# A change to a kernel

A Trainium2 kernel in Tile. Each change is traced through the code before it is run; then its result is given, and at the end why.

## The inputs

From the reference program:

~~~python
D_MODEL = 1024
BATCH = 1
SEQ = 256
DEPTH = 2
HEAD_DIM = 64
ATTN_HEADS = 8
ATTN_WIDTH = ATTN_HEADS * HEAD_DIM
GLA_HEADS = 4
GLA_DK = 64
GLA_DV = 128
GLA_K_WIDTH = GLA_HEADS * GLA_DK
GLA_V_WIDTH = GLA_HEADS * GLA_DV
GLA_GATE_RANK = 16
GLA_TAU = 16.0
GLA_CHUNK = 64
MIX_WIDTH = ATTN_WIDTH + GLA_V_WIDTH
IN_WIDTH = 3 * ATTN_WIDTH + 2 * GLA_K_WIDTH + 2 * GLA_V_WIDTH + GLA_GATE_RANK
D_FF = -(-8 * D_MODEL // (3 * 256)) * 256
ROPE_THETA = 500000.0
ROPE_DIM = HEAD_DIM // 4
DILATED_PATTERNS = ((128, 1), (512, 4), (2048, 16))
N_PATTERNS = len(DILATED_PATTERNS)
N_KEYS = DILATED_PATTERNS[0][0] // DILATED_PATTERNS[0][1] + 1
Q_BLOCK = 128
RMS_EPS = 1e-6
F32 = jnp.float32
DEPTH_2 = 1
N_HEADS_FOX = 8
N_HEADS_MOBA = 8
FOX_WIDTH = N_HEADS_FOX * HEAD_DIM
MOBA_WIDTH = N_HEADS_MOBA * HEAD_DIM
MIX_WIDTH_2 = FOX_WIDTH + MOBA_WIDTH
IN_WIDTH_2 = 3 * FOX_WIDTH + 3 * MOBA_WIDTH + N_HEADS_FOX
MOBA_BLOCK = 256
MOBA_TOPK = 3
MOBA_Q_CHUNK = 64
TOP_K = 4
def setup_inputs(seed=0):
    out = dict(first_inputs(seed))
    for name, value in second_inputs(seed + 1).items():
        if name != "x":
            out[name + "_2"] = value
    return out
def setup_inputs(seed=0):
    import zlib
    import numpy as np
    out = dict(_drawn_inputs(seed))
    spreads = {}
    factors = {'b_ada_2': 4.525,
     'g_pre_mix_2': 6.004,
     'g_post_mix_2': 5.861,
     'b_forget_2': 8.0,
     'rel_bias_2': 3.91,
     'g_pre_ffn_2': 2.726,
     'g_post_ffn_2': 8.0,
     'b_router_2': 6.478,
     'b_gate_up_2': 8.0,
     'b_down_2': 52.876}
    for name, (base, spread) in spreads.items():
        noise = np.random.default_rng([zlib.crc32(name.encode()), seed]).standard_normal(out[name].shape)
        drawn = base * np.exp(spread * noise) if base else spread * noise
        out[name] = jnp.asarray(drawn.astype(out[name].dtype))
    for name, factor in factors.items():
        out[name] = (out[name] * factor).astype(out[name].dtype)
    return out
~~~

## The kernel

This version passes the check below. Parts that the changes do not touch are left out, as marked.

~~~python
import math
from contextlib import ExitStack, contextmanager
import numpy as np
import concourse.bass as bass
import concourse.tile as tile
from concourse import mybir
F32 = mybir.dt.float32
BF16 = mybir.dt.bfloat16
F32R = mybir.dt.float32r
I32 = mybir.dt.int32
U32 = mybir.dt.uint32
AF = mybir.ActivationFunctionType
# ... lines 13 to 16 left out
P = 128
T = 256
D = 1024
KC = D // P
DFF = 2816
NF = DFF // P
NE = 32
NEG = -1e30
EPS = 1e-6
LEVELS = (128, 64, 32, 16, 8, 4, 2)
AHEAD = 2
# ... lines 28 to 34 stand in the diff
NCST = C_CAU + T
C_IOTA = P
def constants():
    c = np.zeros((P, NCST), np.float32)
    p = np.arange(P)
    half = 8
    inv = (np.float32(500000.0) ** (-(np.arange(half, dtype=np.float32) * np.float32(2.0)) / np.float32(16))).astype(np.float32)
    for t in range(2):
        ang = (p + P * t).astype(np.float32)[:, None] * inv[None, :]
        c[:, C_ROPE + 16 * t: C_ROPE + 16 * t + 8] = np.cos(ang)
        c[:, C_ROPE + 16 * t + 8: C_ROPE + 16 * t + 16] = np.sin(ang)
    dist = P + p[:, None] - np.arange(T)[None, :]
    mult = ((dist >= 0) & (dist <= 128)).astype(np.int64)
# ... lines 48 to 58 left out
    for i, n in enumerate(LEVELS):
# ... lines 60 to 64 left out
        same = (u // n) == (t // n)
# ... lines 66 to 81 left out
def kernel_body(ctx, tc, I, out, stop=None, dbg=None):
    nc = tc.nc
    V, S, G, TE = nc.vector, nc.scalar, nc.gpsimd, nc.tensor
    cpool = ctx.enter_context(tc.tile_pool(name="cpool", bufs=1))
    xpool = ctx.enter_context(tc.tile_pool(name="xpool", bufs=1))
    spool = ctx.enter_context(tc.tile_pool(name="spool", bufs=4))
# ... lines 88 to 92 left out
    order = {}
    def nm(s):
        uid[0] += 1
        return f"{s}_{uid[0]}"
    def ps():
        return psum.tile([P, 512], F32, tag="ps", name=nm("ps"))
    def wtile():
        return ring.tile([P, 2048], F32, tag="w", name=nm("w"))
    def small(n, tag, dtype=F32, bufs=4):
        return spool.tile([P, n], dtype, tag=tag, name=nm(tag), bufs=bufs)
    h = cpool.tile([P, 2, D], F32, tag="h", name="h")
    nc.sync.dma_start(h[:, 0, :], I["x"][0:P, :])
    idio = cpool.tile([P, 2 * P], F32, name="idio")
    nc.scalar.dma_start(idio, I["idio"])
    ident = idio[:, :P]
    mhalf = cpool.tile([P, 4], F32, name="mhalf")
    G.memset(mhalf, -0.5)
# ... lines 110 to 116 stand in the diff
    lastd = dram.tile([1, D], F32, name="lastd")
    homed = dram.tile([2, P, D], F32, name="homed")
    cumd = dram.tile([8, T], F32, name="cumd")
    def rstd_from(ss, width):
        n = ss.shape[1]
        r = small(4, "rstd")
        G.tensor_scalar(out=r[:, :n], in0=ss, scalar1=1.0 / width, scalar2=EPS, op0=ALU.mult, op1=ALU.add)
        G.tensor_tensor(out=r[:, :n], in0=r[:, :n], in1=mhalf[:, :n], op=ALU.pow)
        return r
    def square_sum(src, dst, scale=1.0):
        S.activation(jpool.tile([P, 512], BF16, tag="junk", name=nm("junk"))[:, :src.shape[1]], src, AF.Square, scale=scale, accum_out=dst)
    def rstd_row(halves, junk=None):
        ss, r = small(2, "ss"), small(4, "rstd")
        for i, a in enumerate(halves):
            if junk is None:
                square_sum(a, ss[:, i:i + 1], 1.0 / 32.0)
            else:
                S.activation(junk(), a, AF.Square, scale=1.0 / 32.0, accum_out=ss[:, i:i + 1])
        G.tensor_scalar(out=r[:, :1], in0=ss[:, 0:1], scalar1=ss[:, 1:2], scalar2=EPS, op0=ALU.add, op1=ALU.add)
        G.tensor_tensor(out=r[:, :1], in0=r[:, :1], in1=mhalf[:, :1], op=ALU.pow)
        return r
    def gain(row, queue=nc.scalar):
        g = npool.tile([P, D], F32, tag="gain", name=nm("gain"), bufs=3)
# ... lines 140 to 143 left out
    def normed(t, gn, dst=None, shift=None):
        xn = dst if dst is not None else npool.tile([P, D], F32, tag="xn", name=nm("xn"), bufs=3)
        if shift is not None:
            for a, b, g in zip(halves(xn), halves(h[:, t, :]), halves(gn)):
                V.tensor_tensor(out=a, in0=b, in1=g, op=ALU.mult)
        if gn is first_gain:
            ss = small(1, "ss1")
            S.activation(npool.tile([P, D], BF16, tag="mod", name=nm("junk")), h[:, t, :], AF.Square, accum_out=ss)
            r = rstd_from(ss, D)
        else:
            r = rstd_row(halves(h[:, t, :]))
        for i, a in enumerate(halves(xn)):
            if shift is not None:
                V.scalar_tensor_tensor(a, a, r[:, 0:1], halves(shift)[i], ALU.mult, ALU.add)
            else:
                order[V] = V.scalar_tensor_tensor(a, halves(h[:, t, :])[i], r[:, 0:1], halves(gn)[i], ALU.mult, ALU.mult)
        return xn
    class Split:
        def __init__(self, hi, lo):
            self.hi, self.lo = hi, lo
        def h(self, kc, tok=slice(0, T)):
            return self.hi[kc // 4][:, kc % 4, tok]
        def l(self, kc, tok=slice(0, T)):
            return self.lo[kc // 4][:, kc % 4, tok]
        def fill(self, src, groups, tok):
            for i, g in enumerate(groups):
                q = ps()
                for j in range(4):
                    TE.transpose(q[:, j * P:(j + 1) * P], src[:, (4 * i + j) * P:(4 * i + j + 1) * P], ident)
                qv = q.rearrange("p (a b) -> p a b", a=4)
                hv = self.hi[g][:, :, tok]
                order[S] = S.copy(hv, qv)
                order[V] = V.tensor_tensor(out=self.lo[g][:, :, tok], in0=qv, in1=hv.bitcast(F32), op=ALU.subtract)
# ... lines 177 to 180 left out
    def post_norm(t, banks, gp):
        r = rstd_row(banks)
        mg = npool.tile([P, D], F32, tag="xn", name=nm("mg"), bufs=3)
        for a, b, g in zip(halves(mg), banks, halves(gp)):
            V.tensor_tensor(out=a, in0=b, in1=g, op=ALU.mult)
        for a, b in zip(halves(h[:, t, :]), halves(mg)):
            V.scalar_tensor_tensor(a, b, r[:, 0:1], a, ALU.mult, ALU.add)
    class Piece:
        def __init__(self, raw, store=None):
            self.raw, self.store, self.w = raw, store, None
        def split(self):
            if self.w is None:
                if self.store is not None:
# ... lines 194 to 206 left out
        TE.matmul(o, lhsT=ah, rhs=bh, start=first, stop=False)
        TE.matmul(o, lhsT=al, rhs=bh, start=False, stop=False)
        order[TE] = TE.matmul(o, lhsT=ah, rhs=bl, start=False, stop=last)
# ... lines 210 to 225 left out
    def mm_tok(o, x, piece, k0, nk, ks, t):
        wh, wl = piece.split()
        for k in range(2):
            kc = k0 + k
# ... lines 230 to 233 left out
        for kc in range(KC):
# ... lines 235 to 237 left out
        for _ in range(n):
# ... lines 239 to 247 left out
    class First:
# ... lines 249 to 252 left out
        def load(self, parts=1):
            self.pieces = [load_tok(w, c, 0, parts) + load_tok(w, c, 4, parts) for w, c in self.at]
# ... lines 255 to 266 left out
        def run(self, x, stores, late, done):
# ... lines 268 to 274 left out
            for t in range(2):
                o = [ps(), ps()]
                for b, pieces in zip(o, self.pieces):
                    for i, p in enumerate(pieces):
                        mm_tok(b, x, p, 2 * i, KC, (0, KC - 1), t)
                    if then is not None:
# ... lines 281 to 286 left out
    def gemm_feat(w, c0, x, evac, todo):
        for i in range(2):
            for j, p in enumerate(load_feat(w, c0 + 256 * i)):
# ... lines 290 to 293 left out
    class Out:
# ... lines 295 to 297 left out
        def load(self, g):
            return [(half, 4 * g + 2 * i, p) for half in range(2) for i, p in enumerate(load_tok(self.w, half * 512, 4 * g))]
        def front(self, x, todo):
            self.banks = [[ps(), ps()] for _ in range(2)]
            for half, k0, p in self.load(0):
# ... lines 303 to 305 left out
            self.back = self.load(1)
        def rear(self, x, t, ready=None):
            for i, (half, k0, p) in enumerate(self.back):
                mm_tok(self.banks[t][half], x, p, k0, KC, (0, KC - 1), t)
                if i == 1 and ready is not None:
                    ready()
    def attention(qT, kbd, v1, bias, dst):
        sa, sb, sc = [], [], []
        for u in range(4):
# ... lines 315 to 317 left out
            def scores(t=t, h0=h0, nk=nk, st=st):
                s = st["s"] = mix.tile([P, 4, T], F32, tag="s", name=nm("s"), bufs=2)
                for pr in range(2):
# ... lines 321 to 324 left out
                    V.tensor_tensor(out=s[:, 2 * pr:2 * pr + 2, :nk], in0=qv, in1=bias(t, h0 + 2 * pr, 2), op=ALU.add)
# ... lines 326 to 329 left out
                for j in range(4):
                    S.activation(s[:, j, :nk], s[:, j, :nk], AF.Exp, bias=nmx[:, j:j + 1])
            def transposes(t=t, st=st):
                s = st["s"]
                pT = st["pT"] = mix.tile([P, 2, 4, P], F32, tag="pT", name=nm("pT"), bufs=2)
                for kt in range(t + 1):
                    q = ps()
                    for j in range(4):
                        TE.transpose(q[:, j * P:(j + 1) * P], s[:, j, kt * P:(kt + 1) * P], ident)
                    (V.tensor_copy if kt else S.copy)(pT[:, kt].rearrange("p a b -> p (a b)"), q)
# ... lines 340 to 349 left out
            sa.append(scores)
            sb.append(transposes)
            sc.append(values)
        return sa, sb, sc
    def qk_transpose(src, t, dst, diag, scale):
        q = ps()
        for b in range(4):
            TE.transpose(q[:, b * P:(b + 1) * P], src[:, b * P:(b + 1) * P], ident)
        qv = q.rearrange("p (b k) -> p b k", b=4)
        if diag:
            for a in range(2):
                rows = slice(64 * a, 64 * a + 64)
                (V.tensor_copy if a else S.copy)(dst[rows, :, a, toks(t)], qv[rows])
        else:
            S.activation(dst[:, :, toks(t)], qv, AF.Copy, scale=scale)
# ... lines 365 to 372 stand in the diff
        V.tensor_tensor(out=v[:, :, 0, :], in0=a[:, :, 0, :], in1=b[:, :, 1, :], op=ALU.subtract)
        V.tensor_tensor(out=v[:, :, 1, :], in0=a[:, :, 1, :], in1=b[:, :, 0, :], op=ALU.add)
    def log_sigmoid(dst, z, shape, post):
        e = mix.tile(shape, F32, tag="pT", name=nm("lse"), bufs=2)
        V.scalar_tensor_tensor(e, z, -1.0, z, ALU.mult, ALU.min)
        S.activation(e, e, AF.Exp)
        S.activation(e, e, AF.Ln, bias=1.0)
        V.scalar_tensor_tensor(e, z, 0.0, e, ALU.min, ALU.subtract)
        V.tensor_scalar_mul(dst, e, post)
    ada = {"at": 0, "m": None}
    def ada_step():
# ... lines 384 to 394 left out
        for k in range(4):
            w, c = r[:, k * 512:(k + 1) * 512], cond[:, 4 * half + k:4 * half + k + 1]
            if half + k:
                V.scalar_tensor_tensor(m, w, c, m, ALU.mult, ALU.add)
            else:
                V.tensor_scalar(out=m, in0=w, scalar1=c, scalar2=None, op0=ALU.mult)
        if half:
# ... lines 402 to 405 left out
            if i == 5:
                q = ps()
                TE.transpose(q[0:24, :P], col, ident)
                V.tensor_tensor(out=row, in0=row, in1=q[0:24, :P], op=ALU.add)
                nc.scalar.dma_start(modd.rearrange("a (b f) -> (a b) f", f=P)[4 * g - 20:4 * g + 4], row)
    def mod_row(part, tag="xn", bufs=3):
        g = npool.tile([P, D], F32, tag=tag, name=nm("mod"), bufs=bufs)
        nc.scalar.dma_start(g, modd[part].partition_broadcast(P))
        return g
    def mixer1(lay, x, start, late, done, ready, gains):
        w = I["w_in"][lay]
        todo = []
        def tile_(shape, tag, bufs=1, dtype=F32):
            return mix.tile(shape, dtype, tag=tag, name=nm(tag), bufs=bufs)
        def f32r(tag, bufs=1, n=1024):
# ... lines 421 to 426 left out
        G.memset(kbd, 0.0)
        def rotated(o, t):
            a = tile_([P, 512], "s", 2)
            S.copy(a, o)
# ... lines 431 to 435 left out
        todo.append(start.run(x, [lambda: (f32r("big", 4), f32r("big", 4))] * 2 + [lambda: (f32r("pT", 2), f32r("pT", 2)), lambda: (f32r("A"), f32r("sr"))], late, first))
# ... lines 437 to 440 left out
        G.memset(v1[:, :, :, 64:65], 1.0)
        att = tile_([P, 2, 512], "att")
        def bias(t, h0, n):
            b = cst[:, C_DIL + (P if t == 0 else 0):C_DIL + T]
            return b.unsqueeze(1).to_broadcast([P, n, (t + 1) * P])
        sa, sb, sc = attention(qT, kbd, v1, bias, att)
        todo += [sa[0], sa[1]]
        o = gemm_tok(w, 1024, x, todo)
        for t in range(2):
            S.copy(v1[:, t, :, :64], o[t].rearrange("p (a d) -> p a d", a=8))
# ... lines 451 to 454 left out
        S.copy(lowT, low)
        G.memset(lowT[32:33, :], 1.0)
        G.memset(wg, 0.0)
# ... lines 458 to 460 left out
        gl = tile_([P, 2, T], "gl", 1, F32R)
# ... lines 462 to 590 left out
    def ffn1(lay, x, start, late, done, ready):
# ... lines 592 to 603 left out
        for b in range(2, NF // 2):
            ws = [load_feat(I[name][lay], b * 256) for name in ("w_gate", "w_up")]
# ... lines 606 to 641 left out
        order = list(range(NF - 4, NF)) + list(range(NF - 8, NF - 4))
# ... lines 643 to 649 left out
    with ExitStack() as cx:
# ... lines 651 to 654 left out
            return Split(two(xpool.tile([P, KC, T], F32R, tag="xh", name=nm("xh"))), two(xpool.tile([P, KC, T], F32R, tag="xl", name=nm("xl"))))
# ... lines 656 to 667 left out
        def early():
# ... lines 669 to 671 left out
            rb = mix.tile([P, 8], F32, tag="kx", name="rb", bufs=2)
# ... lines 673 to 699 left out
        for lay in range(2):
# ... lines 701 to 707 left out
            nxt = xT()
            done = finish(lambda g=g: g["post"], lambda g=g: g["pre"], None, nxt)
            with tc.tile_pool(name="mix", bufs=1, side="right", reuse_waits="tile") as mix:
# ... lines 711 to 724 left out
            nxt = xT()
            done = finish(lambda g=g: g["post"], lambda g=g: g["pre"], (lambda g=g: g["shift"]) if lay else None, nxt)
            with tc.tile_pool(name="ffn", bufs=1, side="right", reuse_waits="tile") as ffn:
# ... lines 728 to 731 left out
        def mixer2(x, start, late, done):
            w = I["w_in_2"]
            todo = []
            def tile_(shape, tag, bufs=1, dtype=F32):
                return mix.tile(shape, dtype, tag=tag, name=nm(tag), bufs=bufs)
# ... lines 737 to 787 left out
            ba, bb, bc = attention(qT_b, kbd_b, v1_b, bias_b, att[1])
# ... lines 789 to 806 left out
            def rear():
# ... lines 808 to 818 left out
                rest = done(1, end.banks[1])
# ... lines 820 to 842 left out
        def late_mix(late=late):
# ... lines 844 to 847 left out
            V.scalar_tensor_tensor(g["pre"], mod_row(4), 1.0, g["pre"], ALU.add, ALU.mult)
# ... lines 849 to 853 left out
            G.tensor_tensor(out=gf[:, 0:8], in0=gf[:, 0:8], in1=gf[:, 8:16], op=ALU.mult)
# ... lines 855 to 859 left out
        xm = xpool.tile([P, 2, D], F32, tag="xh", name="xm")
        xf = xpool.tile([P, KC, T], F32, tag="xl", name="xf")
        def shifted_bias():
            rc, q = g["router"], ps()
            for kc in range(KC):
                TE.matmul(q[:, :NE], lhsT=g["gf"][:, 16 + kc:17 + kc].to_broadcast([P, P]), rhs=rc[:, kc * NE:(kc + 1) * NE], start=kc == 0, stop=kc == KC - 1)
            b = rc[:, KC * NE:KC * NE + NE]
            V.tensor_tensor(out=b, in0=b, in1=q[:, :NE], op=ALU.add)
        def done(t, banks):
# ... lines 869 to 871 left out
            mg = npool.tile([P, D], F32, tag="xn", name=nm("mg"), bufs=3)
            ht, xt = halves(h[:, t, :]), halves(xm[:, t, :])
            for a, b, c in zip(halves(mg), banks, halves(g["post"])):
                order["mg"] = V.tensor_tensor(out=a, in0=b, in1=c, op=ALU.mult)
            def rest():
                for i, a in enumerate(halves(mg)):
                    V.scalar_tensor_tensor(ht[i], a, r[:, 0:1], ht[i], ALU.mult, ALU.add)
                    V.tensor_tensor(out=xt[i], in0=ht[i], in1=halves(g["pre"])[i], op=ALU.mult)
                g.setdefault("r", []).append(rstd_row(ht))
            return rest
        def columns(t):
            for c in range(0, KC, 4):
                q = ps()
                for j in range(4):
                    TE.transpose(q[:, j * P:(j + 1) * P], xm[:, t, (c + j) * P:(c + j + 1) * P], ident)
                S.copy(xf[:, c:c + 4, toks(t)], q.rearrange("p (a b) -> p a b", a=4))
        def rows(t):
            for a, b in zip(halves(xm[:, t, :]), halves(g["shift"])):
                V.scalar_tensor_tensor(a, a, g["r"][t][:, 0:1], b, ALU.mult, ALU.add)
        iot = idio[:, C_IOTA:C_IOTA + NE]
        def logits(t):
            if t == 0:
                rw = g["rw"] = npool.tile([P, 512], F32, tag="xn", name="rw", bufs=3)
                G.memset(rw[:, :P], 1.0)
                g["xt"] = [ps() for _ in range(2)]
                g["lg"] = []
            q = ps()
            for kc in range(KC):
                order[TE] = TE.matmul(q[:, :NE], lhsT=xf[:, kc, t * P:(t + 1) * P], rhs=g["router"][:, kc * NE:(kc + 1) * NE], start=kc == 0, stop=kc == KC - 1)
            g["lg"].append(q)
        def route(t):
            rw, q, br = g["rw"], g["lg"][t], g["router"][:, KC * NE:KC * NE + NE]
            sel, lg, ex = (rw[:, P + NE * (3 * t + i):P + NE * (3 * t + i + 1)] for i in range(3))
            V.scalar_tensor_tensor(lg, q[:, :NE], g["r"][t][:, 0:1], br, ALU.mult, ALU.add)
            top = spool.tile([P, 8], F32, tag="top", name=nm("top"), bufs=1)
            V.max(top, lg)
            ntop = spool.tile([P, 1], F32, tag="ntop", name=nm("ntop"), bufs=2)
            V.tensor_scalar_mul(ntop, top[:, 0:1], -1.0)
            eg = spool.tile([P, 4], F32, tag="eg", name=nm("eg"), bufs=1)
            se = spool.tile([P, 1], F32, tag="se", name=nm("se"), bufs=2)
            S.activation(eg, top[:, 0:4], AF.Exp, bias=ntop[:, 0:1], accum_out=se)
            S.activation(ex, lg, AF.Exp, bias=ntop[:, 0:1])
            ix = spool.tile([P, 8], U32, tag="ix", name=nm("ix"), bufs=1)
            V.max_index(ix, top, lg)
            ixf = spool.tile([P, 8], F32, tag="ixf", name=nm("ixf"), bufs=1)
            V.tensor_scalar_add(ixf, ix, 1.0)
            V.tensor_scalar(out=sel, in0=iot, scalar1=ixf[:, 0:1], scalar2=None, op0=ALU.is_equal)
            for j in range(1, 4):
                V.scalar_tensor_tensor(sel, iot, ixf[:, j:j + 1], sel, ALU.is_equal, ALU.add)
            g.setdefault("gates", []).append((ex, se, sel))
        def gates(t):
            ex, se, sel = g["gates"][t]
            V.reciprocal(se, se)
            V.scalar_tensor_tensor(gate[:, t, :], ex, se[:, 0:1], sel, ALU.mult, ALU.mult)
        def onehot(dst, slot0, pm, g=None):
            order[V] = V.tensor_scalar(out=dst, in0=idio[:, C_IOTA + slot0:C_IOTA + slot0 + dst.shape[1]], scalar1=pm, scalar2=g, op0=ALU.is_equal,
                            op1=ALU.bypass if g is None else ALU.mult)
# ... lines 929 to 939 stand in the diff
            ones = rw[:, :P]
            sel = [rw[:, P + 3 * NE * i:P + 3 * NE * i + NE] for i in range(2)]
            q = ps()
            if t:
                TE.matmul(q[:, :NE], lhsT=ones, rhs=sel[0], start=True, stop=False)
            TE.matmul(q[:, :NE], lhsT=tri, rhs=sel[t], start=t == 0, stop=True)
            V.scalar_tensor_tensor(posm[:, t, :], q[:, :NE], 1.0, sel[t], ALU.add, ALU.mult)
            if t:
                q = ps()
                for i in range(2):
                    TE.matmul(q[:, :NE], lhsT=ones, rhs=sel[i], start=i == 0, stop=i == 1)
                V.tensor_copy(cnt[:, :NE], q[:, :NE])
                V.tensor_reduce(out=cnt[:, NE:NE + 1], in_=q[:, :NE], axis=AX.X, op=ALU.max)
        mixb = cx.enter_context(tc.tile_pool(name="mixb", bufs=1))
        with tc.tile_pool(name="mix", bufs=1, side="right", reuse_waits="tile") as mix:
# ... lines 955 to 957 left out
        def etile():
            i = RING2[turn[0] % len(RING2)]
# ... lines 960 to 962 left out
            if i == HOME:
                return cpool.tile([P, 2048], F32, tag="h", name=nm("w2"))
            return (ring2 if i < 8 else ring3).tile([P, 2048], F32, tag=f"w{i}", name=nm("w2"))
        class Expert:
            def __init__(self, up, down, split=False, queue=nc.sync):
                self.up, self.down, self.ws, self.wd, self.split, self.queue = up, down, [], [], split, queue
            def load(self, n):
                for _ in range(n):
                    r = etile()
                    if len(self.ws) < KC:
                        self.queue.dma_start(r, self.up(len(self.ws)))
                        self.ws.append(r)
                    else:
                        k = len(self.wd)
                        if self.split and k == KC // 2 - 1:
                            for i in range(2):
                                self.queue.dma_start(r[:, i * D:(i + 1) * D], self.down(k).rearrange("(p k) f -> p k f", k=2)[:, i])
                        else:
                            self.queue.dma_start(r.rearrange("p (k f) -> p k f", k=2), self.down(k).rearrange("(p k) f -> p k f", k=2))
                        self.wd.append(r)
            def rest(self):
                self.load(KC + KC // 2 - len(self.ws) - len(self.wd))
        def expert(e):
            return Expert(lambda kc: I["w_gate_up"][e, kc * P:(kc + 1) * P, :], lambda b: I["w_down_2"][e, b * 256:(b + 1) * 256, :], e == NE - 1)
        first = expert(0)
        first.load(EARLY)
        rear()
        if stop == "mix2":
            return dump(h)
    with ExitStack() as cx:
        mo = cx.enter_context(tc.tile_pool(name="mo", bufs=2, reuse_waits="tile"))
        for t in range(2):
            nc.scalar.dma_start(homed[t], h[:, t, :])
        bb = mo.tile([P, 2, 512], F32R, name="bb", bufs=1)
        now = mo.tile([P, 6, NE], F32, name="now", bufs=1)
        qe = mo.tile([P, 2, NE], F32, name="qe", bufs=1)
# ... lines 999 to 1009 stand in the diff
            for kc in kcs:
                for b in range(2):
                    for a in range(2):
# ... lines 1013 to 1018 stand in the diff
            for b in range(2):
                TE.matmul(banks[b], lhsT=pick.rearrange("p a n -> p (a n)"), rhs=bb[:, b, :], start=False, stop=False)
# ... lines 1021 to 1033 stand in the diff
            for i in range(4):
                TE.transpose(q[:, i * P:(i + 1) * P], av[:, i // 2, i % 2, :], ident)
            aT = mo2.tile([P, 4, P], F32, tag="aT", name=nm("aT"), bufs=1)
            S.copy(aT.rearrange("p a b -> p (a b)"), q)
            qs = [ps(), ps()]
            at = [slice(64 * (b ^ j), 64 * (b ^ j) + 64) for b in range(2)]
            for f in range(KC):
                for b, q in enumerate(qs):
                    c0 = (f % 2) * D + b * 512
                    TE.matmul(q[at[b], :], lhsT=aT[:, f % 4, 64 * (f // 4):64 * (f // 4) + 64], rhs=wd[f // 2][:, c0:c0 + 512], start=f == 0, stop=f == KC - 1)
            for b, q in enumerate(qs):
                S.copy(y[0][at[b], b, :], q[at[b], :])
                V.tensor_tensor(out=y[1][at[b], b, :], in0=q[at[b], :], in1=y[0][at[b], b, :].bitcast(F32), op=ALU.subtract)
        def places():
# ... lines 1048 to 1054 stand in the diff
            return pT
# ... lines 1056 to 1062 stand in the diff
                    copy(gs[64 * i:64 * i + 64, j:j + 1], q[64 * j:64 * j + 64, j:j + 1])
            return gs
        def turned(pT, pg):
            n = pg.shape[2]
            q = ps()
            for t in range(2):
                TE.transpose(q[0:n, t * P:(t + 1) * P], pg[:, t, :], ident)
            S.copy(pT[0:n, :], q[0:n, :T])
        def sums(q, pT, y, t, b, first):
            for i in range(2):
                TE.matmul(q, lhsT=pT[:, b, toks(t)], rhs=y[i][:, b, :], start=first and i == 0, stop=i == 1)
        def combine(pT, y):
            for t in range(2):
                for b, a in enumerate(halves(acc[:, t, :])):
                    q = ps()
                    sums(q, pT, y, t, b, True)
                    V.tensor_tensor(out=a, in0=a, in1=q, op=ALU.add)
        def carry(banks, again=False):
            for t in range(2):
                for a, q in zip(halves(acc[:, t, :]), banks[t]):
                    if again:
                        TE.matmul(q, lhsT=ident, rhs=a, start=False, stop=True)
                    TE.matmul(q, lhsT=ident, rhs=a, start=True, stop=False)
        def extra_xt(slot0, pm):
            op = mo.tile([P, 2, 32], F32R, tag="opos", name=nm("opos"), bufs=1)
            for t in range(2):
                onehot(op[:, t, :], slot0, pm(t))
            xt = mo2.tile([P, KC, 32], F32, tag="aT", name=nm("oxt"), bufs=1)
            q = ps()
            for kc in range(KC):
                for t in range(2):
                    for i, part in enumerate((xmh, xml)):
                        TE.matmul(q[:, 32 * kc:32 * kc + 32], lhsT=part[:, t, kc * P:(kc + 1) * P], rhs=op[:, t, :], start=t + i == 0, stop=t + i == 2)
            S.copy(xt.rearrange("p k n -> p (k n)"), q[:, :KC * 32])
            return xt
        def extra_in(a, xt, sel, ws):
            banks = [ps()[:, :256] for _ in range(2)]
            for b in range(2):
                for i in range(4):
                    TE.matmul(banks[b][32 * i:32 * i + 32, :], lhsT=sel(i // 2).to_broadcast([P, 32]),
                              rhs=bb[:, b, 256 * (i % 2):256 * (i % 2) + 256].bitcast(F32), start=True, stop=False)
            for kc in range(KC):
                for b in range(2):
                    for i in range(4):
                        c0 = b * D + 256 * i
                        TE.matmul(banks[b][32 * i:32 * i + 32, :], lhsT=xt[:, kc, :], rhs=ws[kc][:, c0:c0 + 256], start=False, stop=kc == KC - 1)
            act(a, banks)
        def combine4(pT, y):
            for t in range(2):
                for i in range(4):
                    q, r, a = ps()[:, :256], slice(32 * i, 32 * i + 32), acc[:, t, 256 * i:256 * i + 256]
                    TE.matmul(q, lhsT=pT[r, toks(t)], rhs=y[r, :], start=True, stop=True)
                    V.tensor_tensor(out=a, in0=a, in1=q, op=ALU.add)
        def copies4(v):
            return v.unsqueeze(1).to_broadcast([P, 4, 32])
        def extra_out(a, slot0, pm, gt, wd):
            pg = mo2.tile([P, 512], F32, tag="g", name=nm("opg"), bufs=1)[:, :256].rearrange("p (a b) -> p a b", a=2)
            for t in range(2):
                V.tensor_scalar(out=pg[:, t, :].rearrange("p (a b) -> p a b", a=4), in0=copies4(idio[:, C_IOTA + slot0:C_IOTA + slot0 + 32]),
                                scalar1=pm(t), scalar2=gt(t), op0=ALU.is_equal, op1=ALU.mult)
            q = ps()
            for j in range(2):
                TE.transpose(q[:, j * P:(j + 1) * P], a.rearrange("p (n k) -> p k n", k=2)[:, j, :], ident)
            aT = mo2.tile([P, 4, P], F32, tag="aT", name=nm("oaT"), bufs=1)
            aT, oy = aT[:, :2, :], aT[:, 2:, :].rearrange("p a b -> p (a b)")
            S.copy(aT.rearrange("p a b -> p (a b)"), q[:, :256])
            oT = mo2.tile([P, T], F32, tag="oT", name=nm("oT"), bufs=1)
            turned(oT, pg)
            q = ps()[:, :256]
            for f in range(KC):
                for i in range(4):
                    c0 = (f % 2) * D + 256 * i
# ... lines 1135 to 1160 stand in the diff
            with tc.If(most > P):
                V.tensor_scalar_add(now[:, 0:2, :], posm, -128.0)
                V.tensor_copy(now[:, 2:4, :], gate)
                V.tensor_copy(now[:, 4:6, :], qe)
                with tc.For_i(0, NE, 1) as ei:
                    w = Expert(lambda kc: I["w_gate_up"][bass.ds(ei, 1), kc * P:(kc + 1) * P, :].rearrange("o p f -> (o p) f"),
# ... lines 1167 to 1224 stand in the diff
                    ahead = places(), slot_gates(e + 1)
                if j == 0:
                    if last is not None:
                        combine(*last)
                    if e == NE // 2:
                        g4, bd = [mo.tile([P, 2, 512], F32, tag=tag, name=nm(tag), bufs=1) for tag in ("yh", "yl")]
                        g4, bd = g4[:, :, :P], bd[:, 0, :256]
                        gT = mo2.tile([P, T], F32, tag="oT", name="gT", bufs=1)
                        nc.scalar.dma_start(bd, I["b_down"])
                        for t in range(2):
                            G.tensor_copy(g4[:, t, :].rearrange("p (a b) -> p a b", a=4), copies4(gate[:, t, :]))
                        turned(gT, g4)
                        combine4(gT, bd)
                    y = [mo.tile([P, 2, 512], F32R, tag=tag, name=nm(tag), bufs=1) for tag in ("yh", "yl")]
                if e + 1 == NE:
                    fin = [[psum.tile([P, 512], F32, tag="g1", name=nm("fin")) for _ in range(2)] for _ in range(2)]
                    carry(fin)
            g2(a, w.wd, y, j)
            with tc.If(n > 64):
                extra_out(more[0], 64, pm, gt, w.wd)
                with tc.If(n > 96):
# ... lines 1246 to 1256 stand in the diff
        for t in range(2):
            for b, q in enumerate(fin[t]):
                sums(q, *last, t, b, False)
            r.append(rstd_row(fin[t], lambda: mo2.tile([P, 512], F32, tag="g", name=nm("junk"), bufs=1)))
            for a, q, g in zip(halves(acc[:, t, :]), fin[t], halves(gp2)):
                V.tensor_tensor(out=a, in0=q, in1=g, op=ALU.mult)
        for t in range(2):
            for a, b, o in zip(halves(acc[:, t, :]), halves(home[:, t, :]), halves(out[t * P:(t + 1) * P, :])):
                V.scalar_tensor_tensor(b, a, r[t][:, 0:1], b, ALU.mult, ALU.add)
                nc.sync.dma_start(o, b)
def quarters(b):
    return b.reshape(b.shape[0], 4, -1).transpose(1, 0, 2).reshape(4 * b.shape[0], -1)
def layout(inputs):
    a = {k: np.ascontiguousarray(v) for k, v in inputs.items()}
    return {
# ... lines 1272 to 1279 left out
        "w_gate_up": a["w_gate_up_2"][0], "b_gate_up": quarters(a["b_gate_up_2"][0]), "w_down_2": a["w_down_2"][0], "b_down": quarters(a["b_down_2"][0]),
    }
_OUTS = [((T, D), "float32")]
def kernel(**inputs):
# ... lines 1284 to 1291 left out
    out = nc.dram_tensor("out_0_dram", (T, D), F32, kind="ExternalOutput").ap()
# ... lines 1293 to 1296 left out
    return r.results[0]["out_0_dram"].reshape(1, T, D)
~~~

## The check

Each version is built for the chip and then run in the instruction-level simulator with its race detector on. The run must end, and the outputs must be finite and agree with the reference within bounds. A version can fail by a data race, a semaphore race, a deadlock, NaN or inf, wrong values, a read of memory that it has not written, or a refusal by the build. The simulator fills memory that was never written with NaN and refuses most reads of bytes that still belong to an earlier tile. Tile gives a tile its slot at its first write; tiles of one tag take their slots in the order in which the code first writes them, while other ready work may be reordered; a deadlock over slots is found when the kernel is built. The race detector takes semaphore waits and drains, with what follows from them, as order. Queue order serves between TensorE's matmuls and transposes, except in the row-tile case below; on another engine it does not order a compute instruction's write after an earlier compute instruction's read, whatever the distance. It also counts as data races, when nothing orders them, two engines on one PSUM bank and 32-partition quadrant, reads included; two matmuls from different row tiles of one tiling mode into one bank and quadrant; and two Pool instructions in which different Q7 cores both read or both write the same 16 partitions, the cores being counted from each operand's start partition. A wait on an engine's compute instruction covers its earlier compute instructions. Most reads of SBUF or PSUM bytes last written under another tensor's name are refused, padding included.

## Change 1, to the kernel above

~~~diff
--- before.py
+++ after.py
@@ -28,7 +28,6 @@
 HOME = 99
 RING2 = (-1, 0, 1, -1, 2, 3, 4, 5, 6, 7, -1, -1, 8, 9, 10, 11, 12, HOME)
 EARLY = 10
-MANY = 30
 C_ROPE = 0
 C_DIL = C_ROPE + 32
 C_CAU = C_DIL + T
@@ -110,7 +109,7 @@
     gate = cpool.tile([P, 2, NE], F32, name="gate")
     posm = cpool.tile([P, 2, NE], F32, name="posm")
     cnt = cpool.tile([P, NE + 1], I32, name="cnt")
-    pos = cpool.tile([P, 2, P], F32R, name="pos")
+    pos = cpool.tile([P, 2, 2 * P], F32R, name="pos")
     posf = pos.bitcast(F32)
     toep = dram.tile([P, 8, 384], F32, name="toep")
     modd = dram.tile([6, D], F32, name="modd")
@@ -365,8 +364,8 @@
     def rope(src, t):
         v = src.rearrange("p (a c) -> p a c", a=8)[:, :, :16].rearrange("p a (b c) -> p a b c", b=2)
         cs = cst[:, C_ROPE + 16 * t:C_ROPE + 16 * t + 16]
-        a = spool.tile([P, 8, 2, 8], F32, tag="ropea", name=nm("ra"), bufs=1)
-        b = spool.tile([P, 8, 2, 8], F32, tag="ropeb", name=nm("rb"), bufs=1)
+        a = mix.tile([P, 8, 2, 8], F32, tag="ropea", name=nm("ra"), bufs=1)
+        b = mix.tile([P, 8, 2, 8], F32, tag="ropeb", name=nm("rb"), bufs=1)
         ab = [P, 8, 2, 8]
         V.tensor_tensor(out=a, in0=v, in1=cs[:, 0:8].unsqueeze(1).unsqueeze(1).to_broadcast(ab), op=ALU.mult)
         V.tensor_tensor(out=b, in0=v, in1=cs[:, 8:16].unsqueeze(1).unsqueeze(1).to_broadcast(ab), op=ALU.mult)
@@ -929,11 +928,12 @@
         def spread(e, ts=(0, 1)):
             for j in range(2):
                 for t in ts:
-                    onehot(pos[:, t, 64 * j:64 * j + 64], 0, posm[:, t, e + j:e + j + 1])
+                    for i in range(2 if e else 1):
+                        onehot(pos[:, t, P * i + 64 * j:P * i + 64 * j + 64], 64 * i, posm[:, t, e + j:e + j + 1])
         def first_up(ts=(0, 1), kcs=range(KC)):
             for kc in kcs:
                 for t in ts:
-                    TE.matmul(g["xt"][kc // 4][:, P * (kc % 4):P * (kc % 4) + P], lhsT=xm[:, t, kc * P:(kc + 1) * P], rhs=posf[:, t, :],
+                    TE.matmul(g["xt"][kc // 4][:, P * (kc % 4):P * (kc % 4) + P], lhsT=xm[:, t, kc * P:(kc + 1) * P], rhs=posf[:, t, :P],
                               start=kc % 4 + t == 0, stop=kc % 4 + t == 4)
         def slots(t):
             rw, tri = g["rw"], g["router"][:, KC * NE + NE:]
@@ -999,11 +999,6 @@
         xmh = mo.tile([P, 2, D], F32R, name="xmh", bufs=1)
         xml = xpool.tile([P, 2, D], F32R, tag="xl", name="xml")
         mo2 = cx.enter_context(tc.tile_pool(name="mo2", bufs=2, reuse_waits="tile"))
-        ball = mo.tile([P, 2, 512], F32, tag="yh", name="ball", bufs=1)
-        for i in range(2):
-            nc.sync.dma_start(ball[64 * i:64 * i + 64], I["b_gate_up"].rearrange("(b r) f -> r b f", b=2))
-        S.copy(bb, ball)
-        V.tensor_sub(bb[64:], ball[64:], bb[64:].bitcast(F32))
         V.tensor_tensor(out=qe.rearrange("p a e -> p (a e)"), in0=ident[:, :64], in1=ident[:, 64:], op=ALU.add)
         ring3 = cx.enter_context(tc.tile_pool(name="ring3", bufs=1, reuse_waits="tile"))
         def g1(banks, xt, ws, kcs):
@@ -1013,6 +1008,12 @@
                         c0 = b * D + a * 512
                         order[TE] = TE.matmul(banks[b][64 * a:64 * a + 64, :], lhsT=xt[:, kc, :], rhs=ws[kc][:, c0:c0 + 512], start=kc == 0, stop=kc == KC - 1)
         ARMS = [mybir.EngineType.PE, mybir.EngineType.Activation, mybir.EngineType.DVE]
+        def load_bias():
+            ball = mo.tile([P, 2, 512], F32, tag="yh", name="ball", bufs=1)
+            for i in range(2):
+                nc.sync.dma_start(ball[64 * i:64 * i + 64], I["b_gate_up"].rearrange("(b r) f -> r b f", b=2))
+            S.copy(bb, ball)
+            V.tensor_sub(bb[64:], ball[64:], bb[64:].bitcast(F32))
         def bias(banks, e):
             pick = mo.tile([P, 2, 64], F32R, tag="pick", name=nm("pick"), bufs=1)
             order[G] = G.tensor_copy(pick, qe[:, :, e:e + 1].to_broadcast([P, 2, 64]))
@@ -1021,13 +1022,13 @@
         def act(a, banks, gs=None):
             gl, ln = banks
             V.tensor_scalar(out=a, in0=gl, scalar1=7.0, scalar2=None, op0=ALU.min)
-            S.activation(gl, a, AF.Sigmoid, scale=1.702)
+            order[S] = S.activation(gl, a, AF.Sigmoid, scale=1.702)
             V.tensor_scalar(out=ln, in0=ln, scalar1=7.0, scalar2=-7.0, op0=ALU.min, op1=ALU.max)
             if gs is None:
                 V.tensor_tensor(out=a, in0=a, in1=gl, op=ALU.mult)
             else:
                 V.scalar_tensor_tensor(a, a, gs, gl, ALU.mult, ALU.mult)
-            V.scalar_tensor_tensor(a, ln, 1.0, a, ALU.add, ALU.mult)
+            order[V] = V.scalar_tensor_tensor(a, ln, 1.0, a, ALU.add, ALU.mult)
         def g2(a, wd, y, j):
             q = ps()
             av = a.rearrange("p (b n k) -> p b k n", b=2, k=2)
@@ -1048,7 +1049,7 @@
             pT = mo2.tile([P, 2, T], F32R, tag="pT", name=nm("pT"), bufs=2)
             q = ps()
             for t in range(2):
-                TE.transpose(q[:, t * P:(t + 1) * P], posf[:, t, :], ident)
+                TE.transpose(q[:, t * P:(t + 1) * P], posf[:, t, :P], ident)
             S.copy(pT[:, 0, :], q[:, :T])
             S.copy(pT[0:64, 1, :], q[64:128, :T])
             V.tensor_copy(pT[64:128, 1, :], q[0:64, :T])
@@ -1056,7 +1057,7 @@
         def slot_gates(e):
             q = ps()
             for t in range(2):
-                TE.matmul(q[:, 0:2], lhsT=posf[:, t, :], rhs=gate[:, t, e:e + 2], start=t == 0, stop=t == 1)
+                TE.matmul(q[:, 0:2], lhsT=posf[:, t, :P], rhs=gate[:, t, e:e + 2], start=t == 0, stop=t == 1)
             gs = mo2.tile([P, 2], F32, tag="gs", name=nm("gs"), bufs=2)
             for j in range(2):
                 for i, copy in enumerate((S.copy, V.tensor_copy)):
@@ -1135,26 +1136,35 @@
                     TE.matmul(q[32 * i:32 * i + 32, :], lhsT=aT[:, f % 2, 32 * (f // 2):32 * (f // 2) + 32], rhs=wd[f // 2][:, c0:c0 + 256], start=f == 0, stop=f == KC - 1)
             S.copy(oy, q)
             combine4(oT, oy)
-        def gathered(banks):
-            xt = mo.tile([P, KC, P], F32, tag="xt", name=nm("xt"), bufs=1)
+        def pick_up(banks=None):
+            n = 2 if banks is None else 4
+            if banks is None:
+                banks = [ps() for _ in range(4)]
+                for kc in range(KC):
+                    for t in range(2):
+                        for i, part in enumerate((xmh, xml)):
+                            TE.matmul(banks[kc // 2][:, T * (kc % 2):T * (kc % 2) + T], lhsT=part[:, t, kc * P:(kc + 1) * P], rhs=pos[:, t, :],
+                                      start=kc % 2 + t + i == 0, stop=kc % 2 + t + i == 3)
+            x = mo.tile([P, KC, T], F32, tag="xt", name=nm("xt"), bufs=1)
             for i, q in enumerate(banks):
-                order.setdefault("up", []).append((V.tensor_copy if i % 2 else S.copy)(xt[:, 4 * i:4 * i + 4, :].rearrange("p a b -> p (a b)"), q))
-            return xt
-        def pick_up():
-            banks = [ps() for _ in range(2)]
-            for kc in range(KC):
-                for t in range(2):
-                    for i, part in enumerate((xmh, xml)):
-                        TE.matmul(banks[kc // 4][:, P * (kc % 4):P * (kc % 4) + P], lhsT=part[:, t, kc * P:(kc + 1) * P], rhs=pos[:, t, :],
-                                  start=kc % 4 + t + i == 0, stop=kc % 4 + t + i == 5)
-            return gathered(banks)
+                (V.tensor_copy if i % 2 else S.copy)(x[:, n * i:n * i + n, :512 // n], q.rearrange("p (a b) -> p a b", a=n))
+            return x
         def begin(e, w):
             banks = [psum.tile([P, 512], F32, tag="g1", name=nm("g1")) for _ in range(2)]
             xe = xt[:, :, 64 * (e % 2):64 * (e % 2) + 64]
             g1(banks, xe, w.ws, range(AHEAD))
-            bias(banks, e)
-            return w, banks, xe
-        def many():
+            if e:
+                bias(banks, e)
+            return w, banks, xe, xt[:, :, P + 64 * (e % 2):P + 64 * (e % 2) + 64]
+        def count(e):
+            ne = spool.tile([1, 1], I32, tag="ne", name=nm("ne"), bufs=2)
+            if e > 1:
+                with tc.issue_after(order[G].ins):
+                    G.tensor_copy(ne, cnt[0:1, e:e + 1])
+            else:
+                G.tensor_copy(ne, cnt[0:1, e:e + 1])
+            return nc.values_load(ne[0:1, 0:1], engines=ARMS, min_val=0, max_val=T)
+        def many(a1):
             cmax = spool.tile([1, 1], I32, tag="ne", name="cmax", bufs=2)
             V.tensor_copy(cmax, cnt[0:1, NE:NE + 1])
             most = nc.values_load(cmax[0:1, 0:1], min_val=0, max_val=T)
@@ -1167,58 +1177,62 @@
                                lambda b: I["w_down_2"][bass.ds(ei, 1), b * 256:(b + 1) * 256, :].rearrange("o p f -> (o p) f"))
                     w.rest()
                     for c in range(4):
-                        a1 = mo2.tile([P, 256], F32, tag="og", name=nm("og"), bufs=2)
                         extra_in(a1, extra_xt(32 * c, lambda t: now[:, t, 0:1]), lambda q: now[:, 4 + q, 0:1], w.ws)
                         extra_out(a1, 32 * c, lambda t: now[:, t, 0:1], lambda t: now[:, 2 + t, 0:1], w.wd)
                     then = mo2.tile([P, T], F32, tag="oT", name="then", bufs=1)[:, :6 * NE].rearrange("p (a e) -> p a e", a=6)
                     V.tensor_copy(then[:, :, :NE - 1], now[:, :, 1:])
                     V.tensor_copy(now[:, :, :NE - 1], then[:, :, :NE - 1])
             turn[0] -= KC + KC // 2
-        xt = gathered(g["xt"])
+        xt = pick_up(g["xt"])
         dense.close()
         psum = ctx.enter_context(tc.tile_pool(name="psum2", bufs=4, space=PSUM))
         first.rest()
         nxt = begin(0, first)
         with tc.issue_after(order[TE].ins):
             ahead = places(), slot_gates(0)
-        with tc.issue_after(order["up"][0].ins), tc.issue_after(order["up"][1].ins):
-            for t in range(2):
-                S.copy(xmh[:, t, :], xm[:, t, :])
-                V.tensor_sub(xml[:, t, :], xm[:, t, :], xmh[:, t, :].bitcast(F32))
-        acc = xpool.tile([P, 2, D], F32, tag="xh", name="acc")
-        G.memset(acc, 0.0)
+        n = count(0)
         y = last = None
         for e in range(NE):
             j = e % 2
-            w, banks, xe = nxt
+            w, banks, xe, xs = nxt
             if j == 0:
                 pT, gs = ahead
             if j and e + 1 < NE:
                 spread(e + 1)
             g1(banks, xe, w.ws, range(AHEAD, KC))
             through = order[TE].ins
-            ne = spool.tile([1, 1], I32, tag="ne", name=nm("ne"), bufs=2)
-            with tc.issue_after(order[G].ins):
-                G.tensor_copy(ne, cnt[0:1, e:e + 1])
-            n = nc.values_load(ne[0:1, 0:1], engines=ARMS, min_val=0, max_val=T)
             if e + 1 < NE:
                 nw = expert(e + 1)
-                nw.load(len(RING2) - KC - KC // 2 if e + 1 == MANY else KC + KC // 2)
+                nw.rest()
+            if e == 0:
+                load_bias()
+                bias(banks, 0)
             a = mo2.tile([P, 512], F32, tag="g", name=nm("g"), bufs=1)
             act(a, banks, gs[:, j:j + 1])
+            if e == 0:
+                with tc.issue_after(order[S].ins), tc.issue_after(order[V].ins):
+                    for t in range(2):
+                        S.copy(xmh[:, t, :], xm[:, t, :])
+                        V.tensor_sub(xml[:, t, :], xm[:, t, :], xmh[:, t, :].bitcast(F32))
+                acc = xpool.tile([P, 2, D], F32, tag="xh", name="acc")
+                G.memset(acc, 0.0)
             more = [mo2.tile([P, 256], F32, tag="og", name=nm("og"), bufs=2) for _ in range(2)]
             pm, gt = (lambda t: posm[:, t, e:e + 1]), (lambda t: gate[:, t, e:e + 1])
             sel = lambda q: qe[:, q, e:e + 1]
             with tc.If(n > 64):
-                extra_in(more[0], extra_xt(64, pm), sel, w.ws)
+                extra_in(more[0], xs[:, :, 0:32] if e > 1 else extra_xt(64, pm), sel, w.ws)
                 with tc.If(n > 96):
-                    extra_in(more[1], extra_xt(96, pm), sel, w.ws)
+                    extra_in(more[1], xs[:, :, 32:64] if e > 1 else extra_xt(96, pm), sel, w.ws)
             if e + 1 == NE:
-                gp2 = mo.tile([P, D], F32, tag="xt", name="gp2", bufs=1)
+                gp2 = mo.tile([P, 2 * D], F32, tag="xt", name="gp2", bufs=1)
+                gp2, spare = gp2[:, :D], gp2[:, D:D + 256]
                 nc.scalar.dma_start(gp2, lastd[0].partition_broadcast(P))
                 home = etile().rearrange("p (t d) -> p t d", t=2)
                 for t in range(2):
                     nc.sync.dma_start(home[:, t, :], homed[t])
+                many(spare)
+            if e + 1 < NE:
+                after = count(e + 1)
             with tc.issue_after(through):
                 if j and e + 1 < NE:
                     xt = pick_up()
@@ -1246,11 +1260,9 @@
                     extra_out(more[1], 96, pm, gt, w.wd)
                 if e + 1 == NE:
                     carry(fin, True)
-            if e + 1 == MANY:
-                many()
-                nw.rest()
             if e + 1 < NE:
                 nxt = begin(e + 1, nw)
+                n = after
             if j:
                 last = pT, y
         r = []
~~~

### Trace

**1. Hunks in order.**
- `MANY` goes. `pos` grows to `[P, 2, 256]`, 1 KiB more per partition.
- Rope scratch moves from `spool` to `mix`.
- `spread` fills a second 128-column half for e > 0. `first_up`, `places` and `slot_gates` take `:P`.
- `ball`/`bb` loading becomes `load_bias()`, called at e = 0.
- `act` records `order[S]` and `order[V]`.
- `pick_up` takes four `ps` banks and fills `xt` as `[P, KC, 256]`, 8 KiB instead of 4.
- `begin` skips the bias for e = 0 and returns `xs`. `count` is split out.
- `many(a1)` takes its activation tile as an argument and moves to e = 31, between `act` and `g2`.
- The `xmh`/`xml` copies and `acc` move behind the first `act`. `gp2` doubles and lends `spare`.

**2. `spread` and `pos`.** For e = 0, i = 0 only, so columns 0..127 are written. Does anything read 128..255 then? `first_up`, `places` and `slot_gates` read `:P`. The full-width `rhs=pos[:, t, :]` is in `pick_up()` without banks, first called at e = 1 after `spread(2)`. That fills 0..63 and 128..191 for expert 2, and 64..127 and 192..255 for expert 3. The iota operand `idio[:, 128+64:128+128]` ends at column 256, the tile's width. Closed by `range(2 if e else 1)`.

**3. `pick_up` banks.** With no banks, n = 2 and each bank holds kc = 2i and 2i+1, 256 columns each, which is 512 fp32 and so exactly one bank. Start is true only at kc even, t = 0, i = 0. The odd kc never starts, and its first write finds its bits cleared by the even kc and overwrites; the Trainium skill's PSUM page gives that rule for disjoint columns. Evacuation is `x[:, 2i:2i+2, :256]` from `a=2`. For `g["xt"]`, n = 4 and the slice is `:128`. Shapes agree.

**4. `xs` on the first pair.** Columns 128..255 of the first `xt` are never written. Are they read? `xs[:, :, 0:32] if e > 1 else extra_xt(64, pm)` avoids them for e = 0 and 1. At e = 2, `xt` is the full one from e = 1. For e = 2, `xs` covers 128..191, slots 64..127 of expert 2, and its halves match offsets 64 and 96. Closed.

**5. `load_bias`.** `bb` is first read by `bias(banks, 0)`, directly after `load_bias()`. Expert 1's bias comes in `begin(1, nw)` later. `ball` uses `yh` before `y` does, and its readers precede that reuse. The e = 0 bias follows matmuls that carry `stop=kc == KC - 1`; the PSUM page says `last_mm` has no effect, so adding still works. One doubt: `nw.rest()` stands before the `ball` DMAs on the sync queue, and its positions 0..5 need expert 0's `ws` freed by `extra_in`, which needs `bb`. The `ball` DMAs depend on no weight slot, so as ready work they can be placed ahead of the blocked loads. Not a certain cycle.

**6. Moved copies and `acc`.** `extra_xt` at e = 0 reads `xmh`, `xml`; both are written just above, after `act`. `acc` shares `xh` with `xm`, whose last readers are these copies. `combine4` comes later. Order is kept.

**7. `count`.** `count(0)` and `count(1)` have no `issue_after`; from e = 2 `order[G]` exists from `bias`. `after` is loaded while `n` is still needed by the second `If`, and `n = after` follows that. Tag `ne` has two buffers; `cmax` at e = 31 is the only extra. Fine.

**8. Weight ring in `many`.** Expert 31 takes turns 372..383, positions 12..17 and 0..5, with `wd` at 2..5. `home` takes 384, position 6. `many` takes 385..396, positions 7..17 and 0. It reuses 12..17 and 0, which are expert 31's `ws[0..6]`, last read in `extra_in` above. `wd` and `home` are not touched by the named slots. How -1 entries are served is left out.

**9. `spare`.** `gp2` takes the `xt` slot after the last readers of `xt` (`g1` and `extra_in` of e = 31). `act(a1, banks)` writes `spare` whole, 256 columns, before `extra_out` reads it. That replaces the `og` tile, which would collide with the two live `more` tiles.

**10. The other tags inside `many`.** Which of them hold live tiles at e = 31? `extra_xt` takes `opos` and `aT`; both earlier holders are finished. `extra_out` opens with `pg = mo2.tile([P, 512], F32, tag="g", name=nm("opg"), bufs=1)`. The loop body has, before `many`, `a = mo2.tile([P, 512], F32, tag="g", name=nm("g"), bufs=1)` and `act(a, banks, gs[:, j:j + 1])`. After `many` comes `g2(a, w.wd, y, j)`, which transposes `a`. So `a` of expert 31 is live across the call, in the only `g` slot.

**11. Can `g2` go first?** `pg`'s first write needs `a` released, which needs `g2`'s four transposes of `a`. Those write a `ps` tile. `many` takes `ps` tiles before it in code (`extra_xt`, `extra_in`, `extra_out`), and tiles of one tag are first written in code order, so `g2`'s `ps` tile has to follow them, inside a block scheduled as one unit. `aT` gives the same order: `oxt` and `oaT` of `many` precede `g2`'s. Thus `pg` waits for `g2`, and `g2` waits for `many`. The ordinary `extra_out(more[0], ...)` stands after `g2`, so it does not meet this. In the version before, `many()` stood after `g2` and both `extra_out` calls, when `a` was finished.

**12. Does the runtime branch save it?** `with tc.If(most > P)` is traced whether or not it is taken, so the allocation exists at build time. The cycle does not depend on `most`.

**13. Rest.** Rope scratch in `mix` is written by both multiplications before it is read; `mix` is the pool open where `rope` is used. Space growth is 5 KiB less the rope scratch, and the total cannot be formed from the printed lines.

**14. Weighing.** The slot cycle of tag `g` at e = 31 is certain on every schedule and is found while the kernel is built. The doubt of step 5 would end the same way. A space refusal remains possible but unsupported. The forecast is a deadlock over the `g` slot between `pg` in `many` and `a` awaiting `g2`.

Verdict before the run: it deadlocks (chance of passing: 6 in 100).

### Result

The version deadlocked.

~~~text
DeadlockException: Deadlock detected!
Tile opg_3476_22823 (needed by I-22666, BassTileConditionalBlock from kernel.py::1171) is waiting for a slot of tag 'g' of pool 'mo2' (bufs=1); all of that tag's slots are held by g_3451_22477.
If the tiles on a line above must be live at the same time, raise bufs= for their tag or give some of them another tag.
  line 1305, in kernel: with tile.TileContext(nc) as tc:
~~~

## Trying a fix

Step 10 found this, and step 11 closed the cycle: `opg_3476_22823` is `pg`, `g_3451_22477` is `a` of expert 31, and the waiting block is the branch in `many`. The repair needs 256 other columns for `pg`; `gp2` still has 768 unused beyond `spare`.

~~~diff
--- before.py
+++ after.py
@@ -1117,6 +1117,8 @@
         def copies4(v):
             return v.unsqueeze(1).to_broadcast([P, 4, 32])
-        def extra_out(a, slot0, pm, gt, wd):
-            pg = mo2.tile([P, 512], F32, tag="g", name=nm("opg"), bufs=1)[:, :256].rearrange("p (a b) -> p a b", a=2)
+        def extra_out(a, slot0, pm, gt, wd, room=None):
+            if room is None:
+                room = mo2.tile([P, 512], F32, tag="g", name=nm("opg"), bufs=1)[:, :256]
+            pg = room.rearrange("p (a b) -> p a b", a=2)
             for t in range(2):
                 V.tensor_scalar(out=pg[:, t, :].rearrange("p (a b) -> p a b", a=4), in0=copies4(idio[:, C_IOTA + slot0:C_IOTA + slot0 + 32]),
@@ -1165,5 +1167,5 @@
                 G.tensor_copy(ne, cnt[0:1, e:e + 1])
             return nc.values_load(ne[0:1, 0:1], engines=ARMS, min_val=0, max_val=T)
-        def many(a1):
+        def many(a1, room):
             cmax = spool.tile([1, 1], I32, tag="ne", name="cmax", bufs=2)
             V.tensor_copy(cmax, cnt[0:1, NE:NE + 1])
@@ -1179,5 +1181,5 @@
                     for c in range(4):
                         extra_in(a1, extra_xt(32 * c, lambda t: now[:, t, 0:1]), lambda q: now[:, 4 + q, 0:1], w.ws)
-                        extra_out(a1, 32 * c, lambda t: now[:, t, 0:1], lambda t: now[:, 2 + t, 0:1], w.wd)
+                        extra_out(a1, 32 * c, lambda t: now[:, t, 0:1], lambda t: now[:, 2 + t, 0:1], w.wd, room)
                     then = mo2.tile([P, T], F32, tag="oT", name="then", bufs=1)[:, :6 * NE].rearrange("p (a e) -> p a e", a=6)
                     V.tensor_copy(then[:, :, :NE - 1], now[:, :, 1:])
@@ -1226,10 +1228,10 @@
             if e + 1 == NE:
                 gp2 = mo.tile([P, 2 * D], F32, tag="xt", name="gp2", bufs=1)
-                gp2, spare = gp2[:, :D], gp2[:, D:D + 256]
+                gp2, spare = gp2[:, :D], gp2[:, D:D + 512]
                 nc.scalar.dma_start(gp2, lastd[0].partition_broadcast(P))
                 home = etile().rearrange("p (t d) -> p t d", t=2)
                 for t in range(2):
                     nc.sync.dma_start(home[:, t, :], homed[t])
-                many(spare)
+                many(spare[:, :256], spare[:, 256:])
             if e + 1 < NE:
                 after = count(e + 1)
~~~

With `room` given, `many` asks for no `g` slot, so `a` of expert 31 can stay live until `g2`. The two `tensor_scalar` writes fill all 256 columns before the transposes read them, and no space is added. `many` still precedes `carry(fin)`, so its sums in `acc` are carried. The other tags in the block have finished holders by the printed code; the `-1` weight slots rest on left-out lines, and a hidden second fault remains possible. Chance of passing: 74 in 100.

The patched version stopped with an error in the simulator.

~~~text
RuntimeError: I-8147: start=False matmul into g1_1488_8053 outside an open accumulation group in that PSUM bank (none started, already stopped, or the data belongs to another group): missing start=True?
~~~

### A second try, on top of the first

The `g` cycle is gone: the version now builds and runs, and a fault that the deadlock hid shows. I-8147 is a `start=False` matmul into `g1_1488_8053`, a bank whose group is not open. For expert 0, `begin` skips the bias, `g1` over `range(AHEAD, KC)` stops the group at `kc == KC - 1`, and only then does the moved `bias(banks, 0)` add with `start=False, stop=False`. Step 5 took that as harmless because `last_mm` has no effect on the chip; the simulator refuses it. Later experts add the bias inside `begin`, before the stop. The repair must put expert 0's bias before the last chunk; holding that chunk back keeps the bias late, as the change intends. `pick_up` and `carry` stop only after their last addition.

~~~diff
--- before.py
+++ after.py
@@ -1202,12 +1202,15 @@
             if j and e + 1 < NE:
                 spread(e + 1)
-            g1(banks, xe, w.ws, range(AHEAD, KC))
+            k0 = AHEAD
+            if e == 0:
+                k0 = KC - 1
+                g1(banks, xe, w.ws, range(AHEAD, k0))
+                load_bias()
+                bias(banks, 0)
+            g1(banks, xe, w.ws, range(k0, KC))
             through = order[TE].ins
             if e + 1 < NE:
                 nw = expert(e + 1)
                 nw.rest()
-            if e == 0:
-                load_bias()
-                bias(banks, 0)
             a = mo2.tile([P, 512], F32, tag="g", name=nm("g"), bufs=1)
             act(a, banks, gs[:, j:j + 1])
~~~

Each bank of expert 0 now gets `kc` 0 to 6, the bias, then `kc` 7 with the stop, so every `start=False` matmul meets an open group, in the pattern of the later experts. The `ball` DMAs now precede `nw.rest()`, which also removes the doubt of step 5 about the sync queue. `order[TE]` is still set by the last `g1`. No space is added; a later fault behind this early stop is the remaining risk. Chance of passing: 80 in 100.

The patched version passed the check.

The run confirms both repairs for the check; the patched version was not run on a chip. The first repair removes the deadlock. The second puts the bias where the simulator requires it; on a chip the stop alone would not have lost the late bias. The last chunk of expert 0 now waits for the bias, and the `ball` DMAs come before `nw.rest()`. The words "needs" in the first try and "must" in the second are too strict: the first message also offers raising `bufs=` for tag `g` or giving some of its tiles another tag, and all chunks of expert 0 could run unstopped with the bias carrying the stop. The taken branch of `many` is not proven by a pass.

## Why change 1 failed

Two rules decide. By Tile's rules for slots, a block scheduled as one unit cannot take a slot whose holder is released by an instruction that must follow the block. Before the change, `many()` stood after `g2` and both ordinary `extra_out` calls, so `a` was finished.

The second rule is the simulator's: a matmul with `start=False`, called as this kernel calls it, must find an accumulation group still open in its bank. The Trainium skill's PSUM page gives `last_mm` no observable effect on hardware, so there the late bias would still be added; the simulator closes the group at the stop and refuses it. Before the change, `begin` added every expert's bias after the first `AHEAD` chunks, before the stop.

On a chip. The build stops while the instructions are being ordered, so no program exists and nothing reaches a chip.

The trace in hindsight. Steps 10 and 11 decided the build failure. The ring count in step 8 recounts correctly: turns 372..383 are positions 12..17 and 0..5, `home` takes 6, and `many` takes 7..17 and 0. Step 8 leaves the -1 entries to left-out lines; one of them is position 3, which holds a `wd` tile. The patched version built, so they close no slot cycle there.

Step 5 is false where it lets the bias follow the stop: what holds on the chip was carried over to a simulator that tracks open groups, and the deadlock hid this until the second run. Its other doubt, over the sync queue, did not come true: the holder in the message is the `a` of expert 31, so the scheduler had already passed expert 0, whose `act` needs that bias. The space doubt of step 13 did not come true either: both patched versions built, and the patches neither add nor enlarge a tile.

To carry over. When a call that allocates tiles is moved inside a loop body, list each tag it takes, also inside a conditional block, against the tiles live at the new place. Where slots of a tag are held, check whether the last use of any holder must wait for the moved block, through data or through code order on another tag. When a matmul that accumulates is moved, check that it still comes after its group's start and not after its stop, which it may carry itself.
